# A change to a kernel

A Trainium2 kernel in Tile. Each change is traced through the code before it is run; then its result is given, and at the end why.

## The inputs

From the reference program:

~~~python
D_MODEL = 1024
BATCH = 1
SEQ = 1024
DEPTH = 2
GRID_W = 64
CTX_LEN = 256
N_MIXERS = 4
EPS = 1e-6
ROPE_THETA = 10000.0
Q_BLOCK = 128
FNET_GROUPS = 8
FNET_GROUP_DIM = D_MODEL // FNET_GROUPS
DIFF_HEAD_DIM = 64
DIFF_HEADS = D_MODEL // (2 * DIFF_HEAD_DIM)
HGRN_EXPAND = 128
HGRN_HEADS = D_MODEL // HGRN_EXPAND
HGRN_HEAD_V = D_MODEL // HGRN_HEADS
HGRN_FORGET_DIM = HGRN_HEADS * HGRN_EXPAND
HGRN_CHUNK = 64
GQA_HEAD_DIM = 128
GQA_Q_HEADS = D_MODEL // GQA_HEAD_DIM
GQA_KV_HEADS = 2
GQA_GROUP = GQA_Q_HEADS // GQA_KV_HEADS
D_FF = -(-8 * D_MODEL // (3 * 256)) * 256
N_FNET_LAYERS = len(range(0, DEPTH, N_MIXERS))
N_DIFF_LAYERS = len(range(1, DEPTH, N_MIXERS))
N_HGRN_LAYERS = len(range(2, DEPTH, N_MIXERS))
N_GQA_LAYERS = len(range(3, DEPTH, N_MIXERS))
kernel_name = 'hybrid_interleaved_dit_trunk'
_drawn_inputs = setup_inputs
def setup_inputs(seed: int = 0) -> dict:
    key = jax.random.key(seed)
    ks = iter(jax.random.split(key, 32))
    D = D_MODEL
    def nrm(shape, scale):
        return jax.random.normal(next(ks), shape, jnp.float32) * scale
    def gain(shape):
        return 1.0 + nrm(shape, 0.05)
    return {
        'x': nrm((BATCH, SEQ, D), 1.0),
        'c': nrm((BATCH, D), 1.0),
        'ctx': nrm((BATCH, CTX_LEN, D), 1.0),
        'c_ctx': nrm((D,), 1.0),
        'w_ada': nrm((DEPTH, D, 6 * D), 0.5 * D ** -0.5),
        'b_ada': nrm((DEPTH, 6 * D), 0.02),
        'norm_gain': gain((DEPTH, 2, D)),
        'ffn_w_in': nrm((DEPTH, D, 2 * D_FF), D ** -0.5),
        'ffn_w_out': nrm((DEPTH, D_FF, D), D_FF ** -0.5),
        'fnet_w_out': nrm((N_FNET_LAYERS, D, D), D ** -0.5),
        'fnet_b_out': nrm((N_FNET_LAYERS, D), 0.02),
        'diff_w_in': nrm((N_DIFF_LAYERS, D, 3 * D), D ** -0.5),
        'diff_q_gain': gain((N_DIFF_LAYERS, 2, DIFF_HEAD_DIM)),
        'diff_k_gain': gain((N_DIFF_LAYERS, 2, DIFF_HEAD_DIM)),
        'diff_lambda': nrm((N_DIFF_LAYERS, 4, DIFF_HEAD_DIM), 0.1),
        'diff_subln_gain': gain((N_DIFF_LAYERS, 2 * DIFF_HEAD_DIM)),
        'diff_w_out': nrm((N_DIFF_LAYERS, D, D), D ** -0.5),
        'hgrn_w_in': nrm((N_HGRN_LAYERS, D, 5 * D), D ** -0.5),
        'hgrn_lower_bound': nrm((2, DEPTH, HGRN_FORGET_DIM), 1.0),
        'hgrn_norm_gain': gain((N_HGRN_LAYERS, HGRN_HEAD_V)),
        'hgrn_w_out': nrm((N_HGRN_LAYERS, D, D), D ** -0.5),
        'gqa_w_in': nrm((N_GQA_LAYERS, D, (GQA_Q_HEADS + 2 * GQA_KV_HEADS) * GQA_HEAD_DIM), D ** -0.5),
        'gqa_q_gain': gain((N_GQA_LAYERS, GQA_HEAD_DIM)),
        'gqa_k_gain': gain((N_GQA_LAYERS, GQA_HEAD_DIM)),
        'gqa_w_out': nrm((N_GQA_LAYERS, D, D), D ** -0.5),
    }
def setup_inputs(seed=0):
    import zlib
    import numpy as np
    out = dict(_drawn_inputs(seed))
    spreads = {}
    factors = {'fnet_b_out': 8.0,
     'diff_q_gain': 8.0,
     'diff_k_gain': 8.0,
     'diff_lambda': 4.231,
     'diff_subln_gain': 5.649}
    for name, (base, spread) in spreads.items():
        noise = np.random.default_rng([zlib.crc32(name.encode()), seed]).standard_normal(out[name].shape)
        drawn = base * np.exp(spread * noise) if base else spread * noise
        out[name] = __import__('jax').numpy.asarray(drawn.astype(out[name].dtype))
    for name, factor in factors.items():
        out[name] = (out[name] * factor).astype(out[name].dtype)
    return out
~~~

## The kernel

This version passes the check below. Parts that the changes do not touch are left out, as marked.

~~~python
import math
from contextlib import ExitStack
import numpy as np
import concourse.bass as bass
import concourse.tile as tile
from concourse import mybir
from concourse.masks import make_identity
F32 = mybir.dt.float32
F32R = mybir.dt.float32r
BF16 = mybir.dt.bfloat16
I32 = mybir.dt.int32
AF = mybir.ActivationFunctionType
ALU = mybir.AluOpType
AX = mybir.AxisListType
PSUM = bass.MemoryType.PSUM
DRAM = bass.MemoryType.DRAM
P = 128
D = 1024
NC = D // P
L = 1024
LC = 256
T = L + LC
DFF = 2816
NF = DFF // P
H = 8
HD = 64
EPS = 1e-6
LAM_INIT = 0.8 - 0.6 * math.exp(-0.3)
TGS = [(0, 512, 0), (512, 512, 0), (1024, 256, 1)]
def trunk(tc, a, dbg=None, stop=99):
    nc = tc.nc
    V, S, G, PE = nc.vector, nc.scalar, nc.gpsimd, nc.tensor
    es = ExitStack()
    cst = es.enter_context(tc.tile_pool(name="cst", bufs=1))
    dram = es.enter_context(tc.tile_pool(name="scratch", bufs=1, space=DRAM))
    es.enter_context(tc.tile_pool(name="edge", bufs=1, side="right")).tile([P, 24], F32, name="edge")
    def r32(ap):
        return ap.bitcast(F32)
    def mm3(out, wh, wl, mh, ml, start, stop):
        PE.matmul(out, wh, mh, start=start, stop=False)
        PE.matmul(out, wh, ml, start=False, stop=False)
        PE.matmul(out, wl, mh, start=False, stop=stop)
    def split(hl, src, lo_eng=None):
        S.activation(out=hl[:, 0], in_=src, func=AF.Copy)
        (lo_eng or V).tensor_tensor(out=hl[:, 1], in0=src, in1=r32(hl[:, 0]), op=ALU.subtract)
# ... lines 46 to 58 left out
    def rsqrt_pool(y, v, t, steps=3):
        G.tensor_scalar(y.bitcast(I32), v.bitcast(I32), -0.5, float(0x5F3759DF), op0=ALU.mult, op1=ALU.add)
        G.tensor_scalar(v, v, -0.5, None, op0=ALU.mult)
        for _ in range(steps):
            G.tensor_tensor(out=t, in0=y, in1=y, op=ALU.mult)
            G.tensor_tensor(out=t, in0=t, in1=v, op=ALU.mult)
            G.tensor_scalar(t, t, 1.5, None, op0=ALU.add)
            G.tensor_tensor(out=y, in0=y, in1=t, op=ALU.mult)
    def run(*gens):
        gens = list(gens)
        while gens:
            for g in list(gens):
                try:
                    next(g)
                except StopIteration:
                    gens.remove(g)
    def rsqrt(y, v, t):
        run(rsqrt_ops(y, v, t))
    pend = []
    def later(n, fn):
        pend.append([n, fn])
    def tick(n=1):
        for _ in range(n):
            due = []
            for p in pend:
                p[0] -= 1
                if p[0] <= 0:
                    due.append(p)
            for p in due:
                pend.remove(p)
                p[1]()
    def flush():
        while pend:
            tick()
    ident = cst.tile([P, P], F32, name="ident")
    make_identity(nc, ident)
    ones = cst.tile([P, P], F32, name="ones")
    V.memset(ones, 1.0)
    main = ExitStack()
    ps = main.enter_context(tc.tile_pool(name="ps", bufs=8, space=PSUM, reuse_waits="tile"))
    wp = main.enter_context(tc.tile_pool(name="wp", bufs=8))
    sp = main.enter_context(tc.tile_pool(name="sp", bufs=4))
    up = main.enter_context(tc.tile_pool(name="up", bufs=1))
    turn = [0]
    def unit(k, dtype=F32R):
        return up.tile([P, 2, 512], dtype, name=f"un{k}", bufs=1)
    def bank():
        return ps.tile([P, 512], F32, name="ps")
    def u4():
        turn[0] += 1
        return unit((2, 3, 4, 16, 17)[turn[0] % 5])
    def u4a():
        return u4() if up5 is None else up5.tile([P, 2, 512], F32R, name="u4a", bufs=8)
    up5 = None
    def u2():
        return up.tile([P, 2, 256], F32R, name="u2", bufs=10)
    def s2():
        return sp.tile([P, 512], F32, name="s2", bufs=4)
    late = False
    def whl():
        if late:
            turn[0] += 1
            return kq.tile([P, 2, 512], F32R, name="wo", tag=f"k{turn[0] % 2}") if turn[0] % 8 < 4 else \
                wp.tile([P, 2, 512], F32R, name="whl", bufs=4)
        return wp.tile([P, 2, 512], F32R, name="whl", bufs=8)
    def wbig(name):
        return wp.tile([P, 1024], F32, name=name, tag="whl", bufs=8)
    def wload(src, lo_eng=None, extra=False):
        raw = wp.tile([P, 512], F32, name="raw", tag="araw" if extra else "raw", bufs=2 if extra else 3)
        if len(src.shape) == 3:
            nc.sync.dma_start(raw.rearrange("p (a b) -> p a b", a=src.shape[1]), src)
        else:
            nc.sync.dma_start(raw, src)
        w = whl()
        split(w, raw, lo_eng)
        return w
    def out_units(w, n):
        return [wload(w[h * 512:(h + 1) * 512, n * P:(n + 1) * P].rearrange("(k p) n -> p k n", p=P)) for h in range(2)]
# ... lines 137 to 139 left out
    fm = ph1.enter_context(tc.tile_pool(name="fm", bufs=1, side="right"))
    mo = fm.tile([P, 2, 4, 512], F32R, name="mo")
    me = fm.tile([P, 2, 2, 512], F32R, name="me")
    mc = fm.tile([P, 2, 2, 256], F32R, name="mc")
    cs = cst.tile([P, 2, P], F32, name="cs")
    PAIRS = (0, 2, 1, 3)
# ... lines 146 to 155 left out
    rows1 = fm.tile([112, P], F32, name="rows1")
    rows2 = fm.tile([41, P], F32, name="rows2")
# ... lines 158 to 163 left out
    vec = cst.tile([P, 153], F32, name="vec")
    cond = cst.tile([P, NC, 32], F32, name="cond")
    V.memset(cond, 0.0)
    quarters = cst.tile([P, 2], F32, name="quarters")
# ... lines 168 to 172 left out
    mods = [cst.tile([P, 2, 48], F32, name=f"mods{l}") for l in range(2)]
    def vectors():
        pv = bank()
        PE.transpose(out=pv[:, 0:112], in_=rows1, identity=ident[:112, :112])
        PE.transpose(out=pv[:, 112:153], in_=rows2, identity=ident[:41, :41])
        V.tensor_copy(vec, pv[:, 0:153])
        S.activation(out=cond[:, :, 0], in_=vec[:, 0:8], func=AF.Silu)
        S.activation(out=cond[:, :, 1], in_=vec[:, 8:16], func=AF.Silu)
    def ada_pe(l, half, buf=None):
        ms = []
        n = 0
        for q in range(2):
            pp = bank()
            c0 = half * 1024 + q * 512
            for c4 in range(0, NC, 4):
                ws = []
                for ch in range(c4, c4 + 4):
                    w = buf(n % 8) if buf else \
                        wp.tile([P, 512], F32, name="wada", tag="raw" if n % 5 < 3 else "araw", bufs=3 if n % 5 < 3 else 2)
# ... lines 192 to 205 left out
    def ada_steps(l, blk, conds):
        accs = {c: wp.tile([P, 512], F32, name=f"acc{c}", bufs=1) for c in conds}
        ws = {}
        def load(ch):
            if ch < NC:
                ws[ch] = wp.tile([P, 512], F32, name="aw", tag="araw", bufs=2)
                nc.sync.dma_start(ws[ch], a["w_ada"][l, ch * P:(ch + 1) * P, blk * 512:(blk + 1) * 512])
        load(0)
        for ch in range(NC):
# ... lines 215 to 217 left out
            for c in conds:
# ... lines 219 to 221 left out
                else:
                    pr = w if c == conds[-1] else wp.tile([P, 512], F32, name="prod", bufs=1)
# ... lines 224 to 234 left out
    def ada_chain(l, blks, done):
        for blk, conds in blks:
            yield from ada_steps(l, blk, conds)
            done(blk)
    def pump(g, n):
        for _ in range(n):
            if next(g, "end") == "end":
                return
    def mod(l, c, kind):
        return mods[l][:, c, kind * 8:kind * 8 + 8]
    def amul(l, c, which):
        t = cst.tile([P, NC], F32, name=f"amul{l}{c}{which}")
        V.scalar_tensor_tensor(out=t, in0=mod(l, c, 1 + 3 * which), scalar=1.0, in1=gain[l][which],
                               op0=ALU.add, op1=ALU.mult)
        return t
# ... lines 250 to 258 left out
    def squares(xs, nm, tag="nacc"):
        n = len(xs)
        ss = cst.tile([P, 3, n], F32, name=f"ss{nm}")
        for j, x in enumerate(xs):
            junk = sp.tile([P, 1024], BF16, name="junk", tag=tag, bufs=1 if tag == "nacc" else 4)
            S.activation(out=junk, in_=x, func=AF.Square, accum_out=ss[:, 0, j:j + 1])
        rs[nm] = ss
    def rstd_ops(nm):
        ss = rs[nm]
        V.tensor_scalar(ss[:, 0], ss[:, 0], 1.0 / D, EPS, op0=ALU.mult, op1=ALU.add)
        yield
        yield from rsqrt_ops(ss[:, 1], ss[:, 0], ss[:, 2])
# ... lines 271 to 274 left out
        S.activation(out=xb, in_=xb, func=AF.Copy, scale=r[:, 1:2])
# ... lines 276 to 281 left out
        S.activation(out=fo[i, dh][:, 0], in_=f, func=AF.Copy)
# ... lines 283 to 300 left out
    def odd_mm(pt, i, dc):
        u = fo[i, dc // 4]
        dsl = slice((dc % 4) * P, (dc % 4 + 1) * P)
        mm3(pt, u[:, 0, dsl], u[:, 1, dsl], mo[:, 0, i], mo[:, 1, i], i == PAIRS[0], i == PAIRS[-1])
    def even_mm(dc):
        pt = bank()
        dsl = slice((dc % 4) * P, (dc % 4 + 1) * P)
        for m in range(2):
            msl = slice(m * 256, (m + 1) * 256)
            for j in range(2):
                u = fe[m, j, dc // 4]
                mm3(pt[:, msl], u[:, 0, dsl], u[:, 1, dsl], me[:, 0, j, msl], me[:, 1, j, msl], j == 0, j == 1)
        return pt
    def uslot(dc, e):
        return unit((18, 19, 20, 0, 1, 2, 3, 4)[2 * dc + e]) if dc < 4 else whl()
    def even_evac(dc, pt):
        u = ue[dc] = uslot(dc, 1)
        p3 = pt.rearrange("p (m k) -> p m k", m=2)
        hl = [u[:, s].rearrange("p (k m) -> p m k", m=2) for s in range(2)]
        S.activation(out=hl[0], in_=p3, func=AF.Copy)
        V.tensor_tensor(out=hl[1], in0=p3, in1=r32(hl[0]), op=ALU.subtract)
    def odd_evac(dc, pt):
        uo[dc] = uslot(dc, 0)
        split(uo[dc], pt)
    ada_sc = ada_pe(0, 1)
    half = []
    def own_buf(k):
        if not half:
            for u in (2, 3, 4, 16, 17):
                t = unit(u, F32)
                half.extend(t[:, s] for s in range(2))
        return half[k]
    ada_sh = ada_pe(0, 0)
    pts = {}
    EARLY = 7
# ... lines 336 to 387 left out
    y0 = cst.tile([P, 2, NC], F32, name="y0")
    csu = fm.tile([P, 2, 2, P], F32R, name="csu")
    split(csu, cs)
    def ctx_dft(dc):
        pt = bank()
        for i in range(2):
            f = fc[i, dc // 2]
            dsl = slice((dc % 2) * P, (dc % 2 + 1) * P)
            mm3(pt[:, 0:256], f[:, 0, dsl], f[:, 1, dsl], mc[:, 0, i], mc[:, 1, i], i == 0, i == 1)
        uc = sp.tile([P, 2, 256], F32R, name="uc", tag="s2", bufs=4)
        sc = A1[1][:, dc:dc + 1]
        S.activation(out=uc[:, 0], in_=pt[:, 0:256], func=AF.Copy, scale=sc)
        V.scalar_tensor_tensor(out=uc[:, 1], in0=pt[:, 0:256], scalar=sc, in1=r32(uc[:, 0]), op0=ALU.mult, op1=ALU.subtract)
        return uc
    def group_mats(dc):
        m = fm.tile([P, 2, 2, P], F32R, name="csa", bufs=2)
        sc = A1[0][:, dc:dc + 1]
        S.activation(out=m[:, 0], in_=cs, func=AF.Copy, scale=sc)
        V.scalar_tensor_tensor(out=m[:, 1], in0=cs, scalar=sc, in1=r32(m[:, 0]), op0=ALU.mult, op1=ALU.subtract)
        return m
    def group_dft(dc, uc, ms):
        def group(out, mat, m, u, sl):
            mm3(out, mat[:, 0, m], mat[:, 1, m], u[:, 0, sl], u[:, 1, sl], True, True)
        y2 = unit((16, 17, 15)[dc % 3], F32)
        pp, pq = bank(), bank()
        group(pp[:, 0:258], ms, 0, ue[dc], slice(0, 258))
        group(pq[:, 0:256], ms, 1, ue[dc], slice(256, 512))
        pr = fm.tile([P, 512], F32, name="gp", bufs=2)
        p, q = pr[:, 0:257], pr[:, 257:512]
        S.activation(out=q, in_=pq[:, 1:256], func=AF.Copy)
        S.activation(out=p, in_=pp[:, 0:257], func=AF.Copy)
        pp = bank()
        group(pp[:, 0:256], ms, 0, uo[dc], slice(0, 256))
        group(pp[:, 256:512], ms, 1, uo[dc], slice(256, 512))
        o = s2()
        S.activation(out=o, in_=pp, func=AF.Copy)
# ... lines 424 to 429 left out
        pp = bank()
        group(pp[:, 0:256], csu, 0, uc, slice(0, 256))
        group(pp[:, 256:512], csu, 1, uc, slice(0, 256))
        q = s2()
        S.activation(out=q[:, 1:128], in_=pp[:, 385:512], func=AF.Copy)
# ... lines 435 to 439 left out
        def rest():
            for g in (1, 0):
                yts[g, dc] = unit(8 + dc if g else (5, 6, 7, 18, 19, 20, 0, 1)[dc])
                split(yts[g, dc], y2[:, g])
        def rest_ctx():
            y = u2()
            split(y, yc)
            yts[2, dc] = y
        return rest_ctx, rest
    def xload(g):
        t0, n, c = TGS[g]
        xs = []
        for j in range(n // P):
            x = wbig("xr")
            nc.sync.dma_start(x, (xc if c else xl)[(0 if c else t0) + j * P:(0 if c else t0) + (j + 1) * P, :])
            xs.append(x)
        return xs
    gb = cst.tile([P, 2, NC], F32, name="gb")
    A2 = {}
    ada_g = ada_pe(0, 2)
    def g1_done():
        for c in range(2):
            V.tensor_tensor(out=gb[:, c], in0=mod(0, c, 2), in1=fnet_b, op=ALU.mult)
    def shift():
        sh = sp.tile([P, NC, 2], F32, name="sh", bufs=1)
# ... lines 465 to 467 left out
        for k in range(NC):
            PE.matmul(pz[:, 2 * k:2 * k + 2], cs[:, 0], sh[:, k], start=True, stop=True)
        V.tensor_tensor(out=y0, in0=y0, in1=pz[:, 0:16].rearrange("p (k c) -> p c k", c=2), op=ALU.add)
        hl = sp.tile([P, 2, 2, NC], F32R, name="y0hl", bufs=1)
        V.tensor_copy(hl[:, 0], y0)
        V.tensor_tensor(out=hl[:, 1], in0=y0, in1=r32(hl[:, 0]), op=ALU.subtract)
        for c in range(2):
            for k in range(NC):
                G.tensor_copy(yts[2 * c, k][:, :, 0:1], hl[:, :, c, k:k + 1])
    ycs = sp.tile([P, 2, 256], F32, name="ycs", tag="nacc", bufs=1)
# ... lines 478 to 503 left out
    xp = ph2.enter_context(tc.tile_pool(name="xp", bufs=1, side="right", reuse_waits="tile"))
    XT = xp.tile([P, NC, T], F32, name="XT")
    xt = [XT[:, :, t0:t0 + n] for t0, n, _ in TGS]
    def xturn(g, xs):
        t0, n, c = TGS[g]
        for k in range(NC):
            pt = bank()
            for j, x in enumerate(xs):
                PE.transpose(out=pt[:, j * P:(j + 1) * P], in_=x[:, k * P:(k + 1) * P], identity=ident)
            if k % 2:
                V.tensor_scalar(xt[g][:, k], pt[:, 0:n], gb[:, c, k:k + 1], None, op0=ALU.add)
            else:
                S.activation(out=xt[g][:, k], in_=pt[:, 0:n], func=AF.Identity, bias=gb[:, c, k:k + 1])
    ready = set()
    def norm_mod(g, Am, sh, hs, d1=3, d2=1, pool=False):
        t0, n, c = TGS[g]
        nt = n // P
        acc = sp.tile([P, 512], F32, name="nacc", bufs=1)[:, 0:n]
# ... lines 522 to 529 left out
        def rstd():
            pt = bank()
            for j in range(nt):
                PE.matmul(pt[:, 2 * j:2 * j + 2], acc[:, j * P:(j + 1) * P], ones[:, 0:2], start=True, stop=True)
            sm = sp.tile([P, 3, 8], F32, name="sm", bufs=2)
            v, y, t = sm[:, 0, 0:nt], sm[:, 1, 0:nt], sm[:, 2, 0:nt]
            V.tensor_scalar(v, pt[:, 0:2 * nt:2], 1.0 / D, EPS, op0=ALU.mult, op1=ALU.add)
            rsqrt(y, v, t)
            dg = s2()[:, 0:n].rearrange("p (j q) -> p j q", j=nt)
            V.tensor_tensor(out=dg, in0=ident.unsqueeze(1).broadcast_to([P, nt, P]),
                            in1=y.unsqueeze(2).broadcast_to([P, nt, P]), op=ALU.mult)
            later(d2, lambda: apply(dg))
        def apply(dg):
            rb = bank()[:, 0:n]
            PE.matmul(rb, ones, dg.rearrange("p j q -> p (j q)"), start=True, stop=True)
            for k in range(NC):
                tt = s2()[:, 0:n]
                V.scalar_tensor_tensor(out=tt, in0=xt[g][:, k], scalar=Am[:, k:k + 1], in1=rb,
                                       op0=ALU.mult, op1=ALU.mult)
                S.activation(out=hs[k][:, 0], in_=tt, func=AF.Identity, bias=sh[:, k:k + 1])
                V.scalar_tensor_tensor(out=hs[k][:, 1], in0=tt, scalar=sh[:, k:k + 1], in1=r32(hs[k][:, 0]),
                                       op0=ALU.add, op1=ALU.subtract)
            ready.add(id(hs))
        later(d1, rstd)
    def proj_resid(gs, w, ins, gmod, each=None, first=None):
        nxt = first or out_units(w, 0)
        for nn in range(NC):
            wu, nxt = nxt, out_units(w, nn + 1) if nn + 1 < NC else None
            for g in gs:
                t0, n, c = TGS[g]
                pt = bank()[:, 0:n]
                for k in range(NC):
                    ksl = slice((k % 4) * P, (k % 4 + 1) * P)
                    mm3(pt, wu[k // 4][:, 0, ksl], wu[k // 4][:, 1, ksl], ins(g, k)[:, 0], ins(g, k)[:, 1], k == 0, k == NC - 1)
                xs = xt[g][:, nn]
                V.scalar_tensor_tensor(out=xs, in0=pt, scalar=gmod[c][:, nn:nn + 1], in1=xs, op0=ALU.mult, op1=ALU.add)
# ... lines 566 to 570 left out
    def hunits(g):
        return [u2() if g == 2 else unit(8 + k if g else (5, 6, 7, 18, 19, 20, 0, 1)[k]) for k in range(NC)]
    g1 = [mod(0, c, 2) for c in range(2)]
    hs = {}
    ORD = (1, 0, 2)
    def fnet_norm(g):
        hs[g] = hunits(g)
        norm_mod(g, A2[TGS[g][2]], mod(0, TGS[g][2], 3), hs[g], d1=2, pool=True)
    def ada2_():
        yield from ada_pe(0, 3, own_buf)
        yield from ada_pe(0, 4, own_buf)
        for c in range(2):
            A2[c] = amul(0, c, 1)
        fnet_norm(1)
        yield from ada_pe(0, 5, own_buf)
    ada2 = ada2_()
    def each2(nn):
        pump(ada2, 1)
    def each1(nn):
        if nn == 0:
            shift()
        pump(ada2, 1)
        if nn == 1:
            xr[0] = xload(0)
        if nn == 5:
            xturn(0, xr[0])
            xr[2] = xload(2)
        if nn == 7:
            xturn(2, xr[2])
# ... lines 600 to 604 left out
    def ffn(l, tgs, hs, gmod, per_block, after, last, each=None):
        blocks = [tuple(range(2 * b, 2 * b + 2)) for b in range(NF // 2 - 1)] + [(NF - 2,), (NF - 1,)]
        acts = {}
        def win(f):
            return [[wload(a["ffn_w_in"][l, h * 512:(h + 1) * 512, c0:c0 + P].rearrange("(k p) n -> p k n", p=P))
                     for h in range(2)] for c0 in (f * P, DFF + f * P)]
        def gate_up(f, wu, gs):
            sil = {}
            for part in range(2):
                for g in gs:
                    n = TGS[g][1]
                    pt = bank()[:, 0:n]
                    for k in range(NC):
                        ksl = slice((k % 4) * P, (k % 4 + 1) * P)
                        w = wu[part][k // 4]
                        mm3(pt, w[:, 0, ksl], w[:, 1, ksl], hs[g][k][:, 0], hs[g][k][:, 1], k == 0, k == NC - 1)
                    if part == 0:
                        sil[g] = s2()[:, 0:n]
# ... lines 623 to 628 left out
        def wout(fs):
            return {(f, h): wload(a["ffn_w_out"][l, f * P:(f + 1) * P, h * 512:(h + 1) * 512]) for h in range(2) for f in fs}
        def down(fs, wo, g, each=None):
            t0, n, c = TGS[g]
            for nn in range(NC):
                nsl = slice((nn % 4) * P, (nn % 4 + 1) * P)
                pt = bank()[:, 0:n]
                for f in fs:
# ... lines 637 to 670 left out
    xres = dram.tile([P, NC, L], F32, name="xres")
    h1 = {}
    A3 = {}
    def mods1(blk):
        if blk == 3:
            for c in range(2):
                A3[c] = amul(1, c, 0)
    ada1_ = ada_chain(1, [(blk, (0, 1) if blk < 4 else (0,)) for blk in range(12)], mods1)
    def pace(g):
        def step():
            if next(g, "end") != "end":
                later(1, step)
        step()
    pace(ada2)
    def ada1(b):
        if b == 0:
            for _ in ada2:
                pass
            pace(ada1_)
    def after0(g):
        t0, n, c = TGS[g]
        if c == 0:
            nc.sync.dma_start(xres[:, :, t0:t0 + n], xt[g])
        h1[g] = hunits(g)
        norm_mod(g, A3[c], mod(1, c, 0), h1[g], d1={1: 4, 2: 5, 0: 3}[g], d2=1, pool=g != 1)
# ... lines 696 to 698 left out
    kD = dram.tile([2 * H, P, T], F32, name="kD")
    qD = dram.tile([2 * H, P, L], F32, name="qD")
    vD = dram.tile([2, T, D], F32, name="vD")
    def qkv_w(cb):
        return [wload(a["diff_w_in"][0, k * P:(k + 1) * P, cb * 512:(cb + 1) * 512], extra=k in (3, 4)) for k in range(NC)]
    def qkv_mm(t, ws):
        g, tl = (t // 4, t % 4)
        tsl = slice(tl * P, (tl + 1) * P)
        pt = bank()
        for k in range(NC):
            hk = h1[g][k]
            PE.matmul(pt, hk[:, 0, tsl], ws[k][:, 0], start=k == 0, stop=False)
            PE.matmul(pt, hk[:, 0, tsl], ws[k][:, 1], start=False, stop=False)
            PE.matmul(pt, hk[:, 1, tsl], ws[k][:, 0], start=False, stop=k == NC - 1)
        return pt
    def v_tile(t, cb, ws):
        pt = qkv_mm(t, ws)
        vv = kq.tile([P, 2, 512], F32R, name="vv", tag="q") if cb == 5 and t == 9 else u4()
        split(vv, pt)
        nc.sync.dma_start(vD[:, t * P:(t + 1) * P, (cb - 4) * 512:(cb - 3) * 512].rearrange("s p e -> p s e"), r32(vv))
        tick()
    ws = qkv_w(4)
# ... lines 721 to 727 left out
    qp = ph3.enter_context(tc.tile_pool(name="qp", bufs=1, side="right", reuse_waits="tile"))
    tabs = qp.tile([P, 2, 2, 8, P], F32, name="tabs")
    gns = qp.tile([P, 2, P], F32, name="gns")
    identr = qp.tile([P, P], F32R, name="identr")
# ... lines 732 to 735 left out
    for j, nm in enumerate(("diff_q_gain", "diff_k_gain")):
        nc.sync.dma_start(gns[:, j, :], a[nm].rearrange("o c d -> o (c d)").broadcast_to([P, P]))
    V.tensor_scalar(gns[:, 0, :], gns[:, 0, :], HD ** -0.5, None, op0=ALU.mult)
    for j in range(2):
        for s in range(2):
            for cc in range(2):
                V.tensor_tensor(out=tabs[:, j, s, :, cc * HD:(cc + 1) * HD], in0=rope[s],
                                in1=gns[:, j, cc * HD:(cc + 1) * HD].unsqueeze(1).broadcast_to([P, 8, HD]), op=ALU.mult)
    def q2(nm, bufs=2):
        return qp.tile([P, 512], F32, name=nm, bufs=bufs)
    def qk_tiles(ts, cb, typ, ws, ahead=None):
        n = len(ts)
        sm = sp.tile([P, 3, 16], F32, name="smq", bufs=2)
# ... lines 749 to 757 left out
        def fin(t, hl):
            tr = u4()
            for q in range(2):
                pb = bank().bitcast(F32R)
                for j in range(4):
                    PE.transpose(out=pb[:, j * P:(j + 1) * P], in_=hl[:, q * 4 + j].rearrange("p s d -> p (s d)"), identity=identr)
                S.activation(out=tr[:, q], in_=r32(pb), func=AF.Copy)
            dst = (qD if typ == 0 else kD)
            c8 = (cb % 2) * 8
            nc.sync.dma_start(dst[c8:c8 + 8, :, t * P:(t + 1) * P].rearrange("b p t -> p b t"),
                              r32(tr).rearrange("p s (b t) -> p (s b) t", b=4))
        v, y, tm = (sm[:, q, 0:8 * n] for q in range(3))
        V.tensor_scalar(v, v, 1.0 / HD, EPS, op0=ALU.mult, op1=ALU.add)
        rsqrt(y, v, tm)
        for i, t in enumerate(ts):
            xn, t1 = q2("xn"), q2("t1")
            V.tensor_tensor(out=xn.rearrange("p (b d) -> p b d", b=8), in0=pts[i].rearrange("p (b d) -> p b d", b=8),
                            in1=y[:, 8 * i:8 * i + 8].unsqueeze(2).broadcast_to([P, 8, HD]), op=ALU.mult)
            x4, t4 = (z.rearrange("p (b d) -> p b d", b=4) for z in (xn, t1))
            if t < 8:
# ... lines 778 to 783 left out
            def halves(t=t, t1=t1):
                hl = qp.tile([P, 8, 2, HD], F32R, name="hl", bufs=2)
                xb = t1.rearrange("p (b d) -> p b d", b=8)
                S.activation(out=hl[:, :, 0], in_=xb, func=AF.Copy)
                V.tensor_tensor(out=hl[:, :, 1], in0=xb, in1=r32(hl[:, :, 0]), op=ALU.subtract)
                later(1, lambda: fin(t, hl))
            later(2 + i, halves)
        return nxt
    ws = qkv_w(2)
    for cb, nx in ((2, 3), (3, 0), (0, 1), (1, 5)):
        tiles = range(0, 8 if cb < 2 else 10, 2)
        for t in tiles:
            nxt = qk_tiles((t, t + 1), cb, cb // 2, ws, nx if t == tiles[-1] else None)
        ws = nxt
    heads, queries = {}, {}
    def load_k(h):
        heads[h] = [[kq.tile([P, T], F32R, name=f"k{c}") for c in range(2)]]
        for c in range(2):
            nc.sync.dma_start(r32(heads[h][0][c]), kD[2 * h + c])
    def load_q(h, qg):
        qsl = slice(qg * 512, (qg + 1) * 512)
        qs = kq.tile([P, 2, 2, 512], F32R, name="q")
        for c in range(2):
            src = qD[2 * h + c, :, qsl]
            nc.sync.dma_start(r32(qs[:, c, 0]), src)
            nc.sync.dma_start(r32(qs[0:HD, c, 1]), src[HD:P])
            nc.sync.dma_start(r32(qs[HD:P, c, 1]), src[0:HD])
        queries[h, qg] = qs
    for t in range(10):
        v_tile(t, 5, ws)
        if t == 2:
            flush()
            ph3.close()
            phq = ExitStack()
            kq = phq.enter_context(tc.tile_pool(name="kq", bufs=2, side="right", reuse_waits="tile"))
# ... lines 819 to 823 left out
    op = up3.enter_context(tc.tile_pool(name="op", bufs=1, reuse_waits="tile"))
    def ot(k, dtype):
        return op.tile([P, 2, 512], dtype, name=f"ot{k}")
    xt0_pool = up3.enter_context(tc.tile_pool(name="xt0", bufs=1, reuse_waits="tile"))
    def xt0_tile():
        return xt0_pool.tile([P, NC, 512], F32, name="xt0")
    xt0 = xt0_tile()
    x2 = dram.tile([P, NC, L], F32, name="x2")
    ph4 = ExitStack()
    ap = ph4.enter_context(tc.tile_pool(name="ap", bufs=2, reuse_waits="tile"))
    pss = ph4.enter_context(tc.tile_pool(name="pss", bufs=2, space=PSUM, reuse_waits="tile"))
    pst = ph4.enter_context(tc.tile_pool(name="pst", bufs=2, space=PSUM, reuse_waits="tile"))
    lp = ap.tile([P, 4, HD], F32, name="lp", bufs=1)
    nc.sync.dma_start(lp.rearrange("p a b -> p (a b)"), a["diff_lambda"].rearrange("o a b -> o (a b)").broadcast_to([P, 4 * HD]))
    lpp = ap.tile([P, 2, HD], F32, name="lpp", bufs=1)
    V.tensor_tensor(out=lpp, in0=lp[:, 0:4:2], in1=lp[:, 1:4:2], op=ALU.mult)
    ls = cst.tile([P, 4], F32, name="ls")
    V.tensor_reduce(out=ls[:, 0:2], in_=lpp, axis=AX.X, op=ALU.add)
    S.activation(out=ls[:, 2:4], in_=ls[:, 0:2], func=AF.Exp)
    nlam = cst.tile([P, 1], F32, name="nlam")
    V.tensor_tensor(out=nlam, in0=ls[:, 3:4], in1=ls[:, 2:3], op=ALU.subtract)
    V.tensor_scalar(nlam, nlam, -LAM_INIT, None, op0=ALU.add)
    sg = cst.tile([P, 1], F32, name="sg")
# ... lines 847 to 849 left out
    NE, LEAD, POOLM, RAMP = (11, 3), 5, (0, 2), (1, 3)
    def load_v(h):
        vs = ap.tile([P, 2, 10, P], F32R, name="v")
        for s in range(2):
            nc.sync.dma_start(r32(vs[:, s]), vD[s, :, h * P:(h + 1) * P].rearrange("(t p) e -> p t e", p=P))
        heads[h].append(vs)
    comb = []
    def qk_units(h, qg):
        if (h, qg) not in queries:
            if qg == 0:
                load_k(h)
            load_q(h, qg)
        if qg == 0:
            load_v(h)
        ks, qs = heads[h][0], queries[h, qg]
        st = ap.tile([P, 16, 4], F32, name="st", bufs=6)
        wts = [None] * 4
        es_ = {}
        ct = {}
        def scores(out, c, jsl, ksl):
            PE.matmul(out, qs[:, c, 0, jsl], ks[c][:, ksl], start=True, stop=False)
            PE.matmul(out, qs[:, c, 1, jsl], ks[c][:, ksl], start=False, stop=True)
        def unit(j, c):
            jsl = slice(j * P, (j + 1) * P)
            col = lambda i: st[:, i, j:j + 1]
            sc = pss.tile([P, 2, 512], F32, name="sc")
            for bk in range(2):
                scores(sc[:, bk], c, jsl, slice(bk * 512, (bk + 1) * 512))
            if c == 0:
                ct[j] = pst.tile([P, 2, LC], F32, name="ct", bufs=1)
                for cc in range(2):
                    scores(ct[j][:, cc], cc, jsl, slice(L, T))
            e = ap.tile([P, T], F32, name=f"e{c}", bufs=NE[c])
            V.tensor_scalar(e[:, 0:L], sc.rearrange("p a b -> p (a b)"), -1.0, 3.0e38, op0=ALU.mult, op1=ALU.min, accum_out=col(c))
            V.tensor_scalar(e[:, L:T], ct[j][:, c], -1.0, col(c), op0=ALU.mult, op1=ALU.min, accum_out=col(4 + c))
            S.activation(out=e, in_=e, func=AF.Exp, scale=-1.0, bias=col(4 + c), accum_out=col(10 + c))
            es_[c] = e
            while comb:
                comb.pop()()
            if c == 1:
                e0, e1 = es_[0], es_[1]
                wts[j] = e0
                comb.append(lambda: combine(j, col, e0, e1))
        def combine(j, col, e0, e1):
            V.reciprocal(col(12), col(11))
            V.tensor_scalar(col(13), col(12), col(10), nlam, op0=ALU.mult, op1=ALU.mult, accum_out=col(14))
            if (h, qg) == (0, 0) and j in RAMP:
                V.scalar_tensor_tensor(out=e0, in0=e1, scalar=col(14), in1=e0, op0=ALU.mult, op1=ALU.add)
                return
            if j in POOLM:
                G.tensor_tensor(out=e1, in0=e1, in1=col(14).broadcast_to([P, T]), op=ALU.mult)
            else:
                S.activation(out=e1, in_=e1, func=AF.Copy, scale=col(14))
            G.tensor_tensor(out=e0, in0=e0, in1=e1, op=ALU.add)
        return [lambda j=j, c=c: unit(j, c) for j in range(4) for c in range(2)], st, wts
    posts = {}
    def post(h, qg, po, st):
        both = h < H - 1
        if qg == 0:
            posts[h] = (ap.tile([P, 4, 8], F32, name="sn"), {})
        sn, ons = posts[h]
        of = ap.tile([P, 512], F32, name="of", bufs=1)
        S.activation(out=of, in_=po, func=AF.Copy)
        def p1():
            pt = pst.tile([P, 512], F32, name="pt")
            for j in range(4):
                PE.transpose(out=pt[:, j * P:(j + 1) * P], in_=of[:, j * P:(j + 1) * P], identity=ident)
            on = ap.tile([P, 512], F32, name="on", bufs=2)
            V.tensor_copy(on, pt)
            for j in range(4):
                jk = ap.tile([P, P], BF16, name="jk")
# ... lines 921 to 926 left out
            elif qg:
                later(1, lambda: norm((0, 1)))
        def norm(qs):
            s0, s1, s2_, s3 = (sn[:, i, 4 * qs[0]:4 * qs[-1] + 4] for i in range(4))
            G.tensor_scalar(s1, s1, P * EPS, None, op0=ALU.mult)
            G.tensor_tensor(out=s0, in0=s0, in1=s1, op=ALU.add)
            (rsqrt if qs == (1,) else rsqrt_pool)(s2_, s0, s3)
            for q in qs:
                on = ons[q]
                (G if both else V).tensor_tensor(out=on.rearrange("p (j d) -> p j d", j=4), in0=on.rearrange("p (j d) -> p j d", j=4),
                                                 in1=sn[:, 2, 4 * q:4 * q + 4].unsqueeze(2).broadcast_to([P, 4, P]), op=ALU.mult)
                later(6 + 2 * q if both else 2, lambda q=q, on=on: p2(q, on))
        def p2(q, on):
            pt = pst.tile([P, 512], F32, name="pt")
            for j in range(4):
                PE.transpose(out=pt[:, j * P:(j + 1) * P], in_=on[:, j * P:(j + 1) * P], identity=ident)
            if h % 2 == 0:
                pairs[q] = ot(h + q, F32)
            oT[q, h] = pairs[q][:, h % 2]
            S.activation(out=oT[q, h], in_=pt, func=AF.Copy, scale=sg)
# ... lines 947 to 950 left out
    def need(gi):
        if gi < len(groups) and gi not in info:
            units, st, wts = qk_units(*groups[gi])
            info[gi] = (st, wts)
            stream.extend(units)
    done = 0
    def advance(target):
        nonlocal done
        while done < target:
            if not stream:
                n = len(info)
                if n >= len(groups):
                    while comb:
                        comb.pop()()
                    return
                need(n)
            stream.pop(0)()
            done += 1
    def oproj0():
        w = a["diff_w_out"][0]
        os_ = []
        def osp(k):
            o = ap.tile([P, 2, 512], F32R, name="os", tag="e0" if k < 7 else "e1", bufs=NE[0] if k < 7 else NE[1])
            split(o, oT[0, k])
            os_.append(o)
# ... lines 976 to 979 left out
        raws = ap.tile([P, 5, 512], F32, name="raws", tag="v")
        def weights(nn):
            wu = []
            ring = [raws[:, (2 * nn + h) % 5] for h in range(2)]
            nn %= NC
            for h, raw in enumerate(ring):
                nc.sync.dma_start(raw.rearrange("p (a b) -> p a b", a=4),
                                  w[h * 512:(h + 1) * 512, nn * P:(nn + 1) * P].rearrange("(k p) n -> p k n", p=P))
                u = kq.tile([P, 2, 512], F32R, name="wo", tag=f"k{h}")
                split(u, raw)
                wu.append(u)
            return wu
        for nn in range(NC):
# ... lines 993 to 1001 left out
            if nn % 2 == 0:
                acc = pss.tile([P, 2, 512], F32, name="acc", tag="sc")
            pt = acc[:, nn % 2]
            for k in range(NC):
                if k == 7 and nn == 0:
                    while (0, 7) not in oT:
                        yield
                    osp(7)
                ksl = slice((k % 4) * P, (k % 4 + 1) * P)
                mm3(pt, wu[k // 4][:, 0, ksl], wu[k // 4][:, 1, ksl], os_[k][:, 0], os_[k][:, 1], k == 0, k == NC - 1)
                if k == 3:
                    yield
# ... lines 1014 to 1021 left out
    def os1(k):
        if not k:
            xt1.extend(kq.tile([P, 4, 512], F32, name="xt1", tag="q") for _ in range(2))
        o = ot((0, 2, 4, 1, 3, 6, 5)[k], F32R)
        split(o, oT[1, k])
        osb.append(o)
# ... lines 1028 to 1030 left out
    for gi, (h, qg) in enumerate(groups):
        st, wts = info[gi]
        vs = heads[h][1]
        po = pst.tile([P, 512], F32, name="po", bufs=1)
        for kt in range(10):
            pt = pst.tile([P, 512], F32, name="pt")
            for j in range(4):
                PE.transpose(out=pt[:, j * P:(j + 1) * P], in_=wts[j][:, kt * P:(kt + 1) * P], identity=ident)
            wt = ap.tile([P, 2, 512], F32R, name="wt", bufs=3)
            split(wt, pt)
            advance(8 * (gi + 1) + min(LEAD, L0 + (gi * 10 + kt) // LS) + (8 * (kt + 1) + 9) // 10)
            PE.matmul(po, vs[:, 0, kt], wt[:, 0], start=kt == 0, stop=False)
            PE.matmul(po, vs[:, 1, kt], wt[:, 0], start=False, stop=False)
            PE.matmul(po, vs[:, 0, kt], wt[:, 1], start=False, stop=kt == 9)
            tick()
            if gi == 2 and kt < NC:
                nc.sync.dma_start(xt0[:, kt], xres[:, kt, 0:512])
            if gi == len(groups) - 1:
                pump(op0, 1)
        post(h, qg, po, st)
    while next(op0, "end") != "end":
        tick()
    flush()
# ... lines 1054 to 1059 left out
        def __init__(self, tiles):
            self.tiles = tiles
        def __getitem__(self, i):
            return self.tiles[i[1] // 4][(i[0], i[1] % 4) + i[2:]]
    hp = ExitStack()
    hpool = hp.enter_context(tc.tile_pool(name="held", bufs=1, reuse_waits="tile"))
    psb = hp.enter_context(tc.tile_pool(name="ps5", bufs=1, space=PSUM, reuse_waits="tile"))
    bfree = list(range(8))
    def bget():
        k = bfree.pop(0)
        return k, psb.tile([P, 512], F32, name=f"b{k}")
    def bput(b):
        bfree.append(b[0])
    def hunit(k):
        return ot(k - 20, F32R) if k >= 20 else hpool.tile([P, 2, 512], F32R, name=f"h{k}")
# ... lines 1075 to 1077 left out
    dsh = hpool.tile([P, 32], F32, name="dsh")[:, 0:4]
# ... lines 1079 to 1081 left out
    wp = ph5.enter_context(tc.tile_pool(name="wp5", bufs=1, reuse_waits="tile"))
    def t2(name, bufs):
        return wp.tile([P, 512], F32, name=name, bufs=bufs)
    turn5 = [0]
    def unit5(own):
        turn5[0] = (turn5[0] + 1) % (4 + own)
        if turn5[0] < 4:
            return kq.tile([P, 2, 512], F32R, name="wo", tag=f"k{turn5[0] % 2}")
        return wp.tile([P, 2, 512], F32R, name="whl", bufs=own)
    def wload5(src):
        raw = t2("raw", 3)
        nc.sync.dma_start(raw.rearrange("p (a b) -> p a b", a=4), src)
        w = unit5(4)
        split(w, raw)
        return w
    def proj_units(w, n):
        return [wload5(w[h * 512:(h + 1) * 512, n * P:(n + 1) * P].rearrange("(k p) n -> p k n", p=P)) for h in range(2)]
    stats = {}
    def square(g, k, acc):
        if g == 1 and k == NC - 1:
            stats["sq"] = t2("sq", 2)
            S.activation(out=stats["sq"], in_=xt[g][:, k], func=AF.Square)
        elif k == 0:
            S.activation(out=acc, in_=xt[g][:, k], func=AF.Square)
        else:
            sq = t2("sq", 2)
            S.activation(out=sq, in_=xt[g][:, k], func=AF.Square)
            G.tensor_tensor(out=acc, in0=acc, in1=sq, op=ALU.add)
    def rstd5(g, acc):
# ... lines 1111 to 1115 left out
        sm = hpool.tile([P, 8, 4], F32, name=f"sm{g}")
# ... lines 1117 to 1124 left out
    def spread(g):
        rb = bget()
        PE.matmul(rb[1], ones, stats[g], start=True, stop=True)
        return rb
    def scaled(g, k, rb):
        V.scalar_tensor_tensor(out=xt[g][:, k], in0=xt[g][:, k], scalar=A4[:, k:k + 1], in1=rb[1], op0=ALU.mult, op1=ALU.mult)
    def hl_shift(key, g, k, slot):
        u = hunit(slot)
        S.activation(out=u[:, 0], in_=xt[g][:, k], func=AF.Identity, bias=sh[:, k:k + 1])
        V.scalar_tensor_tensor(out=u[:, 1], in0=xt[g][:, k], scalar=sh[:, k:k + 1], in1=r32(u[:, 0]),
                               op0=ALU.add, op1=ALU.subtract)
        held.setdefault(key, []).append(u)
    def hl_plain(key, src, slot):
        u = hunit(slot)
        split(u, src)
        held.setdefault(key, []).append(u)
    os_ = osb + [wp.tile([P, 2, 512], F32R, name="os7")]
# ... lines 1142 to 1145 left out
    acc1 = hpool.tile([P, 512], F32, name="acc1")
    nxt = first[0]
    rb0 = None
    for nn in range(NC):
        wu, nxt = nxt, proj_units(a["diff_w_out"][0], nn + 1) if nn + 1 < NC else None
        pb = bget()
        for k in range(NC):
            ksl = slice((k % 4) * P, (k % 4 + 1) * P)
            mm3(pb[1], wu[k // 4][:, 0, ksl], wu[k // 4][:, 1, ksl], os_[k][:, 0], os_[k][:, 1], k == 0, k == NC - 1)
        xs = xt[1][:, nn]
        V.scalar_tensor_tensor(out=xs, in0=pb[1], scalar=mod(1, 0, 2)[:, nn:nn + 1], in1=xs, op0=ALU.mult, op1=ALU.add)
# ... lines 1157 to 1170 left out
    wp = ph6.enter_context(tc.tile_pool(name="wp6", bufs=1, reuse_waits="tile"))
    aD = dram.tile([NF, P, L], F32, name="aD")
    EARLYF, LEADP, LEADL, OWN, NB = 3, 4, 9, 2, 10
    efree = list(range(NB))
    def eget():
        k = efree.pop(0)
        return k, wp.tile([P, 512], F32, name=f"e{k}")
    def eput(e):
        efree.append(e[0])
# ... lines 1180 to 1186 left out
    def wcols(c0):
        return w_in[:, c0:c0 + P].rearrange("(k p) n -> p k n", p=P)
    raws, units, again = {}, {}, []
    def load(f, i):
        if i == 1 and f < EARLYF:
            r = wp.tile([P, 1024], F32, name="r4", bufs=2) if f > 1 else \
                hpool.tile([P, 2, 512], F32, name=f"h{18 + f}").rearrange("p s n -> p (s n)")
            nc.sync.dma_start(r.rearrange("p (k n) -> p k n", k=NC), wcols(f * P))
            raws[f, "gate"] = r
        elif i == (1 if f >= EARLYF else 5):
            if 0 < f < EARLYF:
                r = [ot(2 * f + 2 + j, F32).rearrange("p s n -> p (s n)") for j in range(2)]
            elif f % 3 == 0:
                r = [wp.tile([P, 1024], F32, name="r4", bufs=2) for _ in range(2)]
            else:
                q = kq.tile([P, 2, 1024], F32, name="rq", tag="q")
# ... lines 1203 to 1213 left out
    def prep(f, i):
        lo, hi = slice(0, 512), slice(512, 1024)
        e = None
        if i < 3:
            src = (raws[f, "gate"] if f < EARLYF else raws[f][0])[:, lo if i == 1 else hi]
        elif i == 4:
            src = raws[f][1][:, hi]
        else:
            rg, ru = raws[f, "again"] if i == 3 and 0 < f < EARLYF else raws[f]
            e = eget()
            src = e[1]
            if i == 7:
                G.tensor_tensor(out=src, in0=rg[:, lo], in1=ru[:, lo], op=ALU.subtract)
            else:
                G.tensor_tensor(out=src, in0=ru[:, lo], in1=ru[:, hi], op=ALU.add)
                if i != 5:
                    G.tensor_tensor(out=src, in0=src, in1=rg[:, lo], op=ALU.subtract)
                if i == 3:
                    G.tensor_tensor(out=src, in0=rg[:, hi], in1=src, op=ALU.subtract)
        u = units[f, i] = hunit(11 + 2 * f + i) if f < EARLYF and i < 3 else unit5(OWN)
        split(u, src)
        if e:
            eput(e)
    def prod(pt, u, ms, start):
        for k, m in enumerate(ms):
            ksl = slice(k * P, (k + 1) * P)
            PE.matmul(pt, u[:, 0, ksl], m[:, 0], start=start and k == 0, stop=False, skip_group_check=True)
            PE.matmul(pt, u[:, 0, ksl], m[:, 1], start=False, stop=False, skip_group_check=True)
            PE.matmul(pt, u[:, 1, ksl], m[:, 0], start=False, stop=k == len(ms) - 1, skip_group_check=True)
    bx, bw, bz, by, sil, mid, tot, up1 = {}, {}, {}, {}, {}, {}, {}, {}
    def product(f, i):
        where = {1: bx, 2: bw, 5: bz, 6: bx, 7: bx, 4: by, 3: bz}[i]
        if i in (1, 2, 5, 4):
            where[f] = bget()
        prod(where[f][1], units.pop((f, i)), held[i], i in (1, 2, 5, 4))
    def act_out(f, g, e, other):
        G.tensor_tensor(out=e[1], in0=e[1], in1=other[1], op=ALU.mult)
        eput(other)
        nc.sync.dma_start(aD[f, :, g * 512:(g + 1) * 512], e[1])
        eput(e)
    def state(f):
        e = eget()
        S.activation(out=e[1], in_=bx[f][1], func=AF.Copy)
        return e
# ... lines 1258 to 1317 left out
    FIRST = 2
    ups, drs = {}, {}
    def load_first(f):
        q = kq.tile([P, 2, 1024], F32, name="rq", tag="q")
        nc.sync.dma_start(q[:, 0], w_out[f * P:(f + 1) * P, :])
        nc.sync.dma_start(q[:, 1, 0:512], aD[f, :, 0:512])
        drs[f] = q
    def prep_first(f):
        q = drs.pop(f)
        us = [unit5(OWN) for _ in range(3)]
        for u, src in zip(us, (q[:, 1, 0:512], q[:, 0, 0:512], q[:, 0, 512:1024])):
            split(u, src)
        ups[0, f] = us
# ... lines 1331 to 1334 left out
    def ahead(n):
        nonlocal nload, nprep
        while nload < min(len(todo), n + LEADL):
            f, i = todo[nload]
            load_first(i) if f == "down" else load(f, i)
            nload += 1
        while nprep < min(len(todo), n + LEADP):
            f, i = todo[nprep]
            prep_first(i) if f == "down" else prep(f, i)
            nprep += 1
# ... lines 1345 to 1361 left out
    wp = ph7.enter_context(tc.tile_pool(name="wp7", bufs=1, reuse_waits="tile"))
    psb = ph7.enter_context(tc.tile_pool(name="ps7", bufs=1, space=PSUM, reuse_waits="tile"))
    bfree[:] = range(8)
    out = a["out"].rearrange("o t d -> (o t) d")
    TAIL = 6
    xt0 = xt0_tile()
    xt1 = [kq.tile([P, 4, 512], F32, name="xt1", tag="q") for _ in range(2)]
# ... lines 1369 to 1372 left out
    def prep_down(g, f):
        raw = wp.tile([P, 1024], F32, name="wr", bufs=3)
        nc.sync.dma_start(raw, w_out[f * P:(f + 1) * P, :])
        ar = t2("ar", 3)
        nc.sync.dma_start(ar, aD[f, :, g * 512:(g + 1) * 512])
        au = wp.tile([P, 2, 512], F32R, name="au", bufs=8)
        split(au, ar)
        w = wp.tile([P, 2, 1024], F32R, name="wu", bufs=6)
        split(w, raw)
        ups[g, f] = au, w[:, :, 0:512], w[:, :, 512:1024]
    def store(g, k0, k1):
        for j in range(4):
            tsl = slice(j * P, (j + 1) * P)
            pb = bget()
            for k in range(k0, k1):
                PE.transpose(out=pb[1][:, (k - k0) * P:(k - k0 + 1) * P], in_=xt[g][:, k, tsl], identity=ident)
            o = t2("o", 4)
            n = (k1 - k0) * P
            (S.copy if j % 2 else V.tensor_copy)(out=o[:, 0:n], in_=pb[1][:, 0:n])
            bput(pb)
            nc.sync.dma_start(out[g * 512 + j * P:g * 512 + (j + 1) * P, k0 * P:k1 * P], o[:, 0:n])
    stream = [(g, f) for g in range(2) for f in range(NF) if (g, f) not in ups]
    at = 0
    def ahead_down(n):
        nonlocal at
        while at < min(len(stream), n - FIRST):
            prep_down(*stream[at])
            at += 1
# ... lines 1401 to 1403 left out
        def step(f, nn):
            au, *ws = ups[g, f]
            w = ws[nn // 4]
            nsl = slice((nn % 4) * P, (nn % 4 + 1) * P)
            mm3(acc[nn][1], w[:, 0, nsl], w[:, 1, nsl], au[:, 0], au[:, 1], f == 0, f == NF - 1)
# ... lines 1409 to 1432 left out
def _split(m):
    def rnd(x):
        b = np.ascontiguousarray(x, dtype=np.float32).view(np.uint32).astype(np.uint64)
        b = (b + 0x7FF + ((b >> 12) & 1)) & 0xFFFFF000
        return b.astype(np.uint32).view(np.float32)
    hi = rnd(m)
    return np.stack([hi, rnd(m - hi.astype(np.float64))])
def consts():
    l = np.arange(512)[:, None]
    def cols(c, s, n):
        w = 2 * np.pi / n
        return lambda rows: np.concatenate([np.cos(w * ((rows * c) % n)), np.sin(w * ((rows * s) % n))], axis=1)
# ... lines 1445 to 1458 left out
_INS = ["x", "c", "ctx", "c_ctx", "w_ada", "b_ada", "norm_gain", "ffn_w_in", "ffn_w_out", "fnet_w_out", "fnet_b_out",
        "diff_w_in", "diff_q_gain", "diff_k_gain", "diff_lambda", "diff_subln_gain", "diff_w_out"]
def kernel(**inputs):
# ... lines 1462 to 1466 left out
    aps = {k: nc.dram_tensor(f"in_{k}", v.shape, mybir.dt.from_np(v.dtype), kind="ExternalInput").ap()
           for k, v in arrays.items()}
    aps["out"] = nc.dram_tensor("out", (1, L, D), F32, kind="ExternalOutput").ap()
# ... lines 1470 to 1474 left out
~~~

## The check

Each version is built for the chip and then run in the instruction-level simulator with its race detector on. The run must end, and the outputs must be finite and agree with the reference within bounds. A version can fail by a data race, a semaphore race, a deadlock, NaN or inf, wrong values, a read of memory that it has not written, or a refusal by the build. The simulator fills memory that was never written with NaN and refuses most reads of bytes that still belong to an earlier tile. Tile gives a tile its slot at its first write; tiles of one tag take their slots in the order in which the code first writes them, while other ready work may be reordered; a deadlock over slots is found when the kernel is built.

## Change 1, to the kernel above

~~~diff
--- before.py
+++ after.py
@@ -799,7 +799,13 @@
     def load_k(h):
         heads[h] = [[kq.tile([P, T], F32R, name=f"k{c}") for c in range(2)]]
         for c in range(2):
-            nc.sync.dma_start(r32(heads[h][0][c]), kD[2 * h + c])
+            kt, src = r32(heads[h][0][c]), kD[2 * h + c]
+            end = T if c else L
+            nc.sync.dma_start(kt[:, 0:512], src[:, 0:512])
+            nc.sync.dma_start(kt[0:HD, 512:end], src[HD:P, 512:end])
+            nc.sync.dma_start(kt[HD:P, 512:end], src[0:HD, 512:end])
+            if c == 0:
+                nc.sync.dma_start(kt[:, L:T], src[:, L:T])
     def load_q(h, qg):
         qsl = slice(qg * 512, (qg + 1) * 512)
         qs = kq.tile([P, 2, 2, 512], F32R, name="q")
@@ -866,19 +872,21 @@
         wts = [None] * 4
         es_ = {}
         ct = {}
-        def scores(out, c, jsl, ksl):
-            PE.matmul(out, qs[:, c, 0, jsl], ks[c][:, ksl], start=True, stop=False)
-            PE.matmul(out, qs[:, c, 1, jsl], ks[c][:, ksl], start=False, stop=True)
+        def scores(jsl, *parts):
+            for out, c, ksl, low in parts:
+                PE.matmul(out, qs[:, c, 1 - low, jsl], ks[c][:, ksl], start=True, stop=False)
+            for out, c, ksl, low in parts:
+                rows = slice(HD, P) if low else slice(0, HD)
+                PE.matmul(out, qs[rows, c, low, jsl], ks[c][rows, ksl], start=False, stop=True)
         def unit(j, c):
             jsl = slice(j * P, (j + 1) * P)
             col = lambda i: st[:, i, j:j + 1]
             sc = pss.tile([P, 2, 512], F32, name="sc")
-            for bk in range(2):
-                scores(sc[:, bk], c, jsl, slice(bk * 512, (bk + 1) * 512))
+            scores(jsl, *((sc[:, bk], c, slice(bk * 512, (bk + 1) * 512), bk) for bk in range(2)))
             if c == 0:
                 ct[j] = pst.tile([P, 2, LC], F32, name="ct", bufs=1)
                 for cc in range(2):
-                    scores(ct[j][:, cc], cc, jsl, slice(L, T))
+                    scores(jsl, (ct[j][:, cc], cc, slice(L, T), cc))
             e = ap.tile([P, T], F32, name=f"e{c}", bufs=NE[c])
             V.tensor_scalar(e[:, 0:L], sc.rearrange("p a b -> p (a b)"), -1.0, 3.0e38, op0=ALU.mult, op1=ALU.min, accum_out=col(c))
             V.tensor_scalar(e[:, L:T], ct[j][:, c], -1.0, col(c), op0=ALU.mult, op1=ALU.min, accum_out=col(4 + c))
~~~

### Trace

1. The diff, hunk by hunk.
- Hunk 1, `load_k`: one DMA per `c` into `k{c}` (pool `kq`, [128, 1280] F32R) becomes three DMAs for `c=1` and four for `c=0`. Some column ranges swap partition halves 0:64 and 64:128 of `kD[2h+c]`.
- Hunk 2, `scores`: it now takes parts `(out, c, ksl, low)`. It issues all `start=True` matmuls first (128 rows, slot `1-low` of `qs`), then all `stop=True` matmuls (64 rows, slot `low`).
- Hunk 3, `unit`: both banks of `sc` (pool `pss`) go in one call with `low=bk`. Each `ct[j][:, cc]` (pool `pst`) gets its own call with `low=cc`.

2. Layout of `kD` and `qD`. `halves` writes `hl[:, :, 0]` as the rounded part and `hl[:, :, 1]` as the remainder. `fin` transposes `hl[:, q*4+j]` as `(s d)`, so rows 0:64 of each block hold hi and rows 64:128 hold lo.
- `load_q` gives `qs[:, c, 0]` = [qh; ql] and `qs[:, c, 1]` = [ql; qh].
- With k = [kh; kl], the old pair summed qh·kh + ql·kl, then ql·kh + qh·kl: all four terms.

3. Coverage of the k tiles: is every byte written, and only once?
- `c=0`, `end = L` = 1024. Columns 0:512 are written on all partitions as [kh; kl]. Columns 512:1024 are written on 0:64 from `src[HD:P]` and on 64:128 from `src[0:HD]`, giving [kl; kh]. Columns 1024:1280 come from `kt[:, L:T]` as [kh; kl].
- `c=1`, `end = T` = 1280. Columns 0:512 are [kh; kl]; columns 512:1280 are [kl; kh], 768 columns on each half.
- The ranges are disjoint and fill [128, 1280] for both tiles. Source and destination shapes match: [128,512], [64,512] or [64,768], and [128,256]. Both sides are F32 through `r32`, so the SP queue has nothing to cast.
- The same `kD` bytes are read at the same point as before, and tile shapes and tags are unchanged. The first write to `k0` still precedes the first write to `k1`.

4. Arithmetic for `low=0`. This covers `bk=0` (keys 0:512, both `c`) and `cc=0` (keys 1024:1280 of `k0`). Step 3 gives [kh; kl] for all three ranges.
- The first matmul uses `qs[:, c, 1]` = [ql; qh] and gives ql·kh + qh·kl.
- The second uses rows 0:64 of slot 0 (qh) against rows 0:64 of k (kh) and gives qh·kh.
- The sum has three terms; ql·kl is dropped.

5. Arithmetic for `low=1`. This covers `bk=1` (keys 512:1024, both `c`) and `cc=1` (keys 1024:1280 of `k1`). Step 3 gives [kl; kh] for all three ranges; `end = T` supplies the swap for the context keys of `k1`.
- The first matmul uses slot 0, [qh; ql], against [kl; kh] and gives qh·kl + ql·kh.
- The second uses rows 64:128 of slot 1 (qh) against rows 64:128 of k (kh) and gives qh·kh.
- These are the same three terms, and key columns keep their order, so `e` lines up with `vs`.

6. Does losing ql·kl matter? `halves` rounds off the low 12 bits of the mantissa, which puts a remainder near 2^-12 of its value, and ql·kl near 2^-24 of a product. With gains near 8, q elements are about 1 after `HD ** -0.5` and k elements about 8. The 64 dropped terms of about 8·2^-24 each add up to at most about 3e-5 with equal signs, and about 4e-6 with random signs. Scores have a spread near 64, where one fp32 step is 8e-6. The loss is at the level of fp32 rounding of the score itself.

7. Accumulation bits for `sc`. The tile is [128, 2, 512] F32, 4 KiB per partition, so `sc[:, 0]` is bank A and `sc[:, 1]` is bank B. The order is start A, start B, stop A, stop B.
- Does start B clear the bits of A? The Trainium skill, "PSUM — Partial Sum Buffer", states that a first matmul clears only the bank holding its output, on the quadrants it writes. A's bits survive.
- The output partitions come from `jsl`, 128 columns of the stationary operand, in both matmuls. The 64-row matmul therefore adds on the same 128 partitions and 512 columns that the first one set.

8. Accumulation bits for `ct`. The tile is [128, 2, 256] F32, 2 KiB, one bank C for both `cc`. The loop `for cc in range(2)` makes separate calls, so the order is start C[0:256], stop C[0:256], start C[256:512], stop C[256:512]. Group 0 is closed before the second start clears the bank's bits, and that clear leaves the data.

9. Row tiles on TensorE. The Trainium skill, "PSUM — Partial Sum Buffer", warns that writes from different row tiles of one tiling mode into one bank collide, and Tile gives such pairs queue order only. The sequence for `unit(0,0)` is: full→A, full→B, rows 0:64→A, rows 64:128→B, full→C, rows 0:64→C, full→C, rows 64:128→C.
- The adjacent pair on disjoint rows writes A and B, two banks.
- In C, could rows 0:64 (`cc=0`) overlap rows 64:128 (`cc=1`)? Between them stands the 128-row start of `cc=1`, which occupies every row group and so shares rows with both neighbours. The Trainium skill, "TensorE: Matmul & The Clock Gate", gives concurrency to matmuls in distinct row groups and states that matmuls start and end in program order. No two disjoint row tiles are adjacent in C.
- For `unit(0,1)`, the other `sc` slot is used, starting with two full matmuls, and there is no `ct` work. A middle unit (2,0) and the last unit (3,1) repeat these patterns. Reuse of `ct` (bufs=1) follows the VectorE read `ct[j][:, c]` and begins with a full matmul.
- Interleaved transposes and `po` matmuls use all 128 rows and other tiles.

10. Operand legality. `qs[rows, ...]` and `ks[c][rows, ...]` both start at partition 0 or both at 64, which are legal tile positions and match each other. The contraction is 64 on both operands, the output starts at partition 0, and it has 512 or 256 fp32 columns within one bank. Both operands remain F32R in SBUF.

11. Waits. No block is removed, and the matmul count per unit is unchanged. Each matmul reads a k range written by one or two of the new DMAs, and Tile derives those waits from the tile accesses. The setup lines near `kq` are left out, and the diff does not touch them.

12. Weighing. Coverage, layouts, bits and operands agree, and the dropped term is at rounding level. The riskiest new access is the rows 64:128 write into bank C after the rows 0:64 write. It is closed by the separate call `scores(jsl, (ct[j][:, cc], cc, slice(L, T), cc))`, whose full-row start separates the two. A bank-conflict report there is possible but not supported by the traced order. The version is expected to pass.

Verdict before the run: it passes the check (chance of passing: 80 in 100).

### Result

The version failed with a data race.

~~~text
PsumBankConflict: PSUM bank conflict (core 0): PE WRITE(ct_12969) and the earlier PE WRITE(ct_12969) both use PSUM bank 4, partitions 0-31, and nothing orders them: the earlier instruction is PE instruction #7674 and engine PE is only synchronized with PE instructions through #7668. PSUM collision: two Tensor Engine matmuls from different row tiles (stationary operands at SBUF partitions 0 and 64, tiling mode 64x128) write the same PSUM bank quadrant (partitions 0-127 and 0-127) without ordering. The PE array runs different row tiles of one tiling mode concurrently; on trn2 this is NRT error 1004 (PSUM_COLLISION) at 4 or more fp32 columns per matmul and silently wrong sums at 1-2 columns.
Prior Instruction I-12971 :  PE Matmult out=[dt.float32@ct_12969_set:[[512, 128], [1, 256]]] in=[dt.float32r@k0_12708_set+1024:[[1280, 64], [1, 256]], dt.float32r@q_12717_set:[[2048, 64], [1, 128]]] start_tensor_calc=False stop_tensor_calc=True tile_size=(64, 128) tile_position=(0, 0)  update:S[PE_49]+=2
Current Instruction I-12973 :  PE Matmult wait:S[DMAHW2_49]>=1008 out=[dt.float32@ct_12969_set+256:[[512, 128], [1, 256]]] in=[dt.float32r@k1_12709_set+82944:[[1280, 64], [1, 256]], dt.float32r@q_12717_set+132608:[[2048, 64], [1, 128]]] start_tensor_calc=False stop_tensor_calc=True tile_size=(64, 128) tile_position=(64, 0)  update:S[PE_49]++1
~~~

## Trying a fix

The message names two TensorE writes into one `ct` bank: I-12971 writes columns 0:256 from `k0` and `q` rows 0:64, I-12973 columns 256:512 from `k1` and `q` rows 64:128. The `k1` offset 82944 is 64*1280+1024, so both are `stop=True` context matmuls of `unit(0, 0)`. `low=cc` in the `ct` call gives them different row tiles of mode 64x128. The full-row start issued between them, on which step 9 relied, adds no wait; PE is synchronized only through #7668. A repair must keep one row tile per bank. A second `ct` bank does not fit: `sc` takes four banks, `ct` and `po` one each, `pt` two. So both context groups need `low` 0, and the context columns of `k1` must return to [kh; kl]. `sc` already keeps one row tile per bank.

~~~diff
--- before.py
+++ after.py
@@ -801,10 +801,9 @@
         for c in range(2):
             kt, src = r32(heads[h][0][c]), kD[2 * h + c]
-            end = T if c else L
+            end = L
             nc.sync.dma_start(kt[:, 0:512], src[:, 0:512])
             nc.sync.dma_start(kt[0:HD, 512:end], src[HD:P, 512:end])
             nc.sync.dma_start(kt[HD:P, 512:end], src[0:HD, 512:end])
-            if c == 0:
-                nc.sync.dma_start(kt[:, L:T], src[:, L:T])
+            nc.sync.dma_start(kt[:, L:T], src[:, L:T])
     def load_q(h, qg):
         qsl = slice(qg * 512, (qg + 1) * 512)
@@ -887,5 +886,5 @@
                 ct[j] = pst.tile([P, 2, LC], F32, name="ct", bufs=1)
                 for cc in range(2):
-                    scores(jsl, (ct[j][:, cc], cc, slice(L, T), cc))
+                    scores(jsl, (ct[j][:, cc], cc, slice(L, T), 0))
             e = ap.tile([P, T], F32, name=f"e{c}", bufs=NE[c])
             V.tensor_scalar(e[:, 0:L], sc.rearrange("p a b -> p (a b)"), -1.0, 3.0e38, op0=ALU.mult, op1=ALU.min, accum_out=col(c))
~~~

Every 64-row write to `ct` now uses rows 0:64, so queue order suffices there. In each `sc` slot the first bank always sees rows 0:64 and the second rows 64:128, also when the slot is reused. Both k tiles are covered by 512, 512 and 256 columns, and the same three terms remain. `k1` takes one more DMA, as `k0` already does. The remaining risk is a numeric bound on the dropped ql·kl, which the race may have hidden. Chance of passing: 88 in 100.

The patched version passed the check.

The run confirms that the context matmuls were the fault and that the dropped ql·kl stays within the bounds; the patched version was not run on a chip. The patch cures the fault by giving `ct` one row tile, and adds no wait. "both context groups need `low` 0" is too strong: `low` 1 for both, with both context ranges swapped, also keeps one row tile. "A repair must keep one row tile per bank" is too strong as well: a completion wait between the two row tiles' writes would also order them. The patch gives up only the `k1` context swap; no other printed place needs mending.

## Why change 1 failed

The PSUM page that step 9 cites leaves it to software to synchronize different row tiles that write one bank, and Tile adds only queue order. Before the change, every `ct` matmul used all 128 rows, so `ct` had no second row tile. On trn2 such a collision gives error 1004 at 256 columns; whether the intervening full matmul prevents the overlap was not run on a chip.

The trace in hindsight. Step 9 named the exact pair and then dismissed it: "Between them stands the 128-row start of `cc=1`, which occupies every row group and so shares rows with both neighbours." It assumed that only adjacent row tiles collide. Matmuls ending in program order does not mean that the first write has finished when a later matmul starts; the page cited there describes the drain of one matmul overlapping the fill of the next. The same step had already stated that Tile gives such pairs queue order only.

Step 12 repeated the error with "It is closed by the separate call": separate calls keep the accumulation groups apart (step 8, correct) but add no wait. The arithmetic of steps 4 to 6 holds, and the patched version keeps the same three terms.

To carry over. When a change gives matmuls partial-row operands at different start partitions, list the PSUM bank and quadrants each row tile writes; two row tiles of one tiling mode that write the same quadrant of one bank need separate banks or quadrants, or a completion wait or an explicit drain between them, or else the writes to that bank need one common row tile. A full-row matmul between them in the queue is not to be counted as that wait.
